# A change to a kernel

A Trainium2 kernel in Tile for eight cores. Each change is traced through the code before it is run; then its result is given, and at the end why.

## The inputs

From the reference program:

~~~python
D_MODEL = 1024
BATCH = 1
SEQ = 256
DEPTH = 2
N_MIXERS = 2
N_SSD_LAYERS = (DEPTH + 1) // 2
N_SC_LAYERS = DEPTH // 2
RMS_EPS = 1e-5
D_FF = 2816
SSD_EXPAND = 2
SSD_D_INNER = SSD_EXPAND * D_MODEL
SSD_HEAD_DIM = 64
SSD_N_HEADS = SSD_D_INNER // SSD_HEAD_DIM
SSD_N_GROUPS = 4
SSD_HEADS_PER_GROUP = SSD_N_HEADS // SSD_N_GROUPS
SSD_D_STATE = 128
SSD_CONV_W = 4
SSD_CHUNK = 128
SSD_CONV_DIM = SSD_D_INNER + 2 * SSD_N_GROUPS * SSD_D_STATE
SSD_IN_DIM = SSD_D_INNER + SSD_CONV_DIM + SSD_N_HEADS
SSD_DT_MIN = 1e-3
SSD_DT_MAX = 1e-1
SC_CONV_W = 3
kernel_name = "hybrid_ssd_shortconv_macaron"
_drawn_inputs = setup_float32
def setup_float32(seed: int = 0) -> dict:
    key = jax.random.key(0)
    ks = jax.random.split(key, 20)
    f32 = jnp.float32
    nrm = lambda k, shape, fan_in: jax.random.normal(k, shape, f32) * (fan_in ** -0.5)
    x = jax.random.normal(ks[0], (BATCH, SEQ, D_MODEL), f32)
    norm_w = 1.0 + 0.01 * jax.random.normal(ks[1], (DEPTH, 3, D_MODEL), f32)
    ffn_w_gate = nrm(ks[2], (DEPTH, 2, D_MODEL, D_FF), D_MODEL)
    ffn_w_up = nrm(ks[3], (DEPTH, 2, D_MODEL, D_FF), D_MODEL)
    ffn_w_down = nrm(ks[4], (DEPTH, 2, D_FF, D_MODEL), D_FF)
    ssd_w_in = nrm(ks[5], (N_SSD_LAYERS, D_MODEL, SSD_IN_DIM), D_MODEL)
    ssd_conv_w = nrm(ks[6], (N_SSD_LAYERS, SSD_CONV_W, SSD_CONV_DIM), SSD_CONV_W)
    ssd_conv_b = 0.01 * jax.random.normal(ks[7], (N_SSD_LAYERS, SSD_CONV_DIM), f32)
    dt0 = jnp.exp(jax.random.uniform(ks[8], (N_SSD_LAYERS, SSD_N_HEADS), f32)
                  * (math.log(SSD_DT_MAX) - math.log(SSD_DT_MIN)) + math.log(SSD_DT_MIN))
    ssd_dt_bias = dt0 + jnp.log(-jnp.expm1(-dt0))
    ssd_a_log = jnp.log(jax.random.uniform(ks[9], (N_SSD_LAYERS, SSD_N_HEADS), f32, 1.0, 16.0))
    ssd_d = 1.0 + 0.1 * jax.random.normal(ks[10], (N_SSD_LAYERS, SSD_N_HEADS), f32)
    ssd_norm_w = 1.0 + 0.01 * jax.random.normal(ks[11], (N_SSD_LAYERS, SSD_D_INNER), f32)
    ssd_w_out = nrm(ks[12], (N_SSD_LAYERS, SSD_D_INNER, D_MODEL), SSD_D_INNER)
    sc_w_in = nrm(ks[13], (N_SC_LAYERS, D_MODEL, 3 * D_MODEL), D_MODEL)
    sc_conv_w = nrm(ks[14], (N_SC_LAYERS, SC_CONV_W, D_MODEL), SC_CONV_W)
    sc_w_out = nrm(ks[15], (N_SC_LAYERS, D_MODEL, D_MODEL), D_MODEL)
    final_norm_w = 1.0 + 0.01 * jax.random.normal(ks[16], (D_MODEL,), f32)
    return {"x": x, "norm_w": norm_w, "ffn_w_gate": ffn_w_gate, "ffn_w_up": ffn_w_up,
            "ffn_w_down": ffn_w_down, "ssd_w_in": ssd_w_in, "ssd_conv_w": ssd_conv_w,
            "ssd_conv_b": ssd_conv_b, "ssd_dt_bias": ssd_dt_bias, "ssd_a_log": ssd_a_log,
            "ssd_d": ssd_d, "ssd_norm_w": ssd_norm_w, "ssd_w_out": ssd_w_out,
            "sc_w_in": sc_w_in, "sc_conv_w": sc_conv_w, "sc_w_out": sc_w_out,
            "final_norm_w": final_norm_w}
def setup_float32(seed=0):
    import zlib
    import numpy as np
    out = dict(_drawn_inputs(seed))
    spreads = {}
    factors = {'norm_w': 2.96,
     'ssd_conv_b': 4.222,
     'ssd_norm_w': 21.238,
     'final_norm_w': 32.724,
     'ssd_d': 8.0}
    for name, (base, spread) in spreads.items():
        noise = np.random.default_rng([zlib.crc32(name.encode()), seed]).standard_normal(out[name].shape)
        drawn = base * np.exp(spread * noise) if base else spread * noise
        out[name] = __import__('jax').numpy.asarray(drawn.astype(out[name].dtype))
    for name, factor in factors.items():
        out[name] = (out[name] * factor).astype(out[name].dtype)
    return out
def setup_inputs():
    return {k: jnp.asarray(v).astype(jnp.bfloat16) for k, v in setup_float32(0).items()}
~~~

## The kernel

This version passes the check below. Parts that the changes do not touch are left out, as marked.

~~~python
from concourse import mybir
import concourse.bass as bass
BF = mybir.dt.bfloat16
F32 = mybir.dt.float32
ALU = mybir.AluOpType
ACTF = mybir.ActivationFunctionType
ET = mybir.EngineType
D = 1024
FL = 352
EPS = 1e-5
SHARD = ("core_a", "core_b", "hbm")
def input_shard_spec():
    return {
        "ffn_w_gate": (None, None, None, SHARD),
        "ffn_w_up": (None, None, None, SHARD),
        "ffn_w_down": (None, None, SHARD, None),
        "ssd_w_out": (None, SHARD, None),
        "ssd_norm_w": (None, SHARD),
        "ssd_dt_bias": (None, SHARD),
        "ssd_a_log": (None, SHARD),
        "ssd_d": (None, SHARD),
        "sc_conv_w": (None, None, SHARD),
        "sc_w_out": (None, SHARD, None),
    }
def kernel(tc, ins, outs):
    nc = tc.nc
    with (
        tc.sbuf_pool(name="wts", bufs=1) as wp,
        tc.sbuf_pool(name="cst", bufs=1) as cp,
        tc.sbuf_pool(name="xch", bufs=1) as xp,
        tc.sbuf_pool(name="wrk", bufs=1) as sp,
        tc.psum_pool(name="ps", bufs=1) as pp,
    ):
        K = Kern(tc, nc, ins, outs, wp, cp, xp, sp, pp)
        K.build()
class Kern:
    def __init__(self, tc, nc, ins, outs, wp, cp, xp, sp, pp):
        self.tc, self.nc, self.ins, self.outs = tc, nc, ins, outs
        self.wp, self.cp, self.xp, self.sp, self.pp = wp, cp, xp, sp, pp
    def after(self, inst, anchors):
        for a in anchors:
            self.tc.add_manual_dep(inst.ins, a.ins.name,
                                   mybir.DependencyInfo(mybir.DependencyClass.Sync, mybir.DependencyReason.SCHED_ONLY),
                                   reason="keep the DMA queues free for the exchanges")
    def alloc(self):
        wp, cp = self.wp, self.cp
        self.wf = {}
        for i in range(4):
            self.wf[i] = (wp.tile([128, 8 * FL + 32], BF, name=f"wg{i}"), wp.tile([128, 8 * FL + 32], BF, name=f"wu{i}"),
                          wp.tile([128, 3, D], BF, name=f"wd{i}"))
        self.w_dt = wp.tile([128, 8, 4], BF, name="w_dt")
        self.w_xi = wp.tile([128, 8, 512], BF, name="w_xi")
        self.w_z = wp.tile([128, 8, 256], BF, name="w_z")
        self.w_so = wp.tile([128, 2, D], BF, name="w_so")
        self.w_sc = wp.tile([128, 8, 384], BF, name="w_sc")
        self.w_sco = wp.tile([128, D], BF, name="w_sco")
        self.stage = cp.tile([48, 128], BF, name="stage")
        self.stage2 = cp.tile([21, 128], BF, name="stage2")
        self.brow = cp.tile([128, 512], BF, name="brow")
        self.h4 = cp.tile([128, 3, 4], BF, name="h4")
        self.fw = cp.tile([128, D], BF, name="fw")
        self.xs = {(h, j): cp.tile([128, D], BF, name=f"xs{h}{j}") for h in range(2) for j in range(2)}
        self.xs_n = {0: 0, 1: 0}
    def ffn_pieces(self, i):
        ins, S = self.ins, self.nc.sync
# ... lines 66 to 78 left out
    def loads_early(self):
        nc, ins, xp = self.nc, self.ins, self.xp
        V = nc.vector
        x = ins["x"]
        self.xin = {h: xp.tile([128, D], BF, name=f"x0_{h}") for h in range(2)}
# ... lines 84 to 139 left out
    def loads_rows(self):
        gpl = (self.pid_pl // 2) * 128
        cw, st, P = self.ins["ssd_conv_w"][0], self.stage2, self.nc.gpsimd
        P.dma_start(out=st[0:8, :], in_=cw[:, bass.ds(self.pid_pl * 256, 256)].rearrange("k (c p) -> k c p", p=128))
        P.dma_start(out=st[8:12, :], in_=cw[:, bass.ds(gpl + 2048, 128)])
        P.dma_start(out=st[12:16, :], in_=cw[:, bass.ds(gpl + 2560, 128)])
        P.dma_start(out=st[16:19, :], in_=self.ins["sc_conv_w"][0])
        P.dma_start(out=st[19:21, :], in_=self.ins["ssd_norm_w"].rearrange("a (m p) -> (a m) p", p=128))
    def release(self, key, anchor):
        for p in self.queue.pop(key, []):
            self.after(p(), anchor)
    def consts_early(self):
        nc, cp = self.nc, self.cp
        V, P = nc.vector, nc.gpsimd
        identf = cp.tile([128, 128], F32, name="identf")
        P.memset(identf[:], 0.0)
        P.affine_select(out=identf[:], in_=identf[:], compare_op=ALU.not_equal, fill=1.0,
                        base=0, pattern=[[-1, 128]], channel_multiplier=1)
        self.ones_b = cp.tile([128, 128], BF, name="ones_b")
        V.memset(self.ones_b[:], 1.0)
        self.ones32 = cp.tile([128, 128], F32, name="ones32")
        V.memset(self.ones32[:], 1.0)
        self.mhalf = cp.tile([128, 1], F32, name="mhalf")
        V.memset(self.mhalf[:], -0.5)
        self.ident = cp.tile([128, 128], BF, name="ident")
        self.ident32 = cp.tile([128, 128], F32, name="ident32")
        self.identf = identf
    def consts_ident(self):
        V = self.nc.vector
        V.tensor_copy(self.ident[:], self.identf[:])
        V.tensor_scalar(self.ident32[:], self.identf[:], 32.0, None, ALU.mult)
    def consts_mid(self):
        nc, cp = self.nc, self.cp
        V, P = nc.vector, nc.gpsimd
        self.sel1 = cp.tile([128, 128], BF, name="sel1")
        self.selh = cp.tile([128, 128], BF, name="selh")
        self.selr = cp.tile([128, 128], BF, name="selr")
        for t in (self.sel1, self.selh, self.selr):
            V.memset(t[:], 0.0)
        with nc.allow_low_precision("one-hot sum"):
            V.tensor_reduce(out=self.sel1[:, 0:16], in_=self.ident.rearrange("p (r t) -> p t r", t=16),
                            axis=mybir.AxisListType.X, op=ALU.add)
        V.tensor_scalar(self.selh[:, 0:16], self.sel1[:, 0:16], 0.5, None, ALU.mult)
        V.tensor_copy(self.selr[:, 0:16], self.ident[:, 0:16])
        self.triu = cp.tile([128, 128], F32, name="triu")
        P.memset(self.triu[:], 1.0)
        P.affine_select(out=self.triu[:], in_=self.triu[:], compare_op=ALU.is_ge, fill=0.0,
                        base=0, pattern=[[1, 128]], channel_multiplier=-1)
        self.mneg = cp.tile([128, 128], BF, name="mneg")
        P.memset(self.mneg[:], 0.0)
        P.affine_select(out=self.mneg[:], in_=self.mneg[:], compare_op=ALU.is_ge, fill=-1e30,
                        base=0, pattern=[[1, 128]], channel_multiplier=-1)
        self.xpad = cp.tile([128, 2, 2, 2, 128], BF, name="xpad")
        self.xapad = cp.tile([128, 2, 2, 128], BF, name="xapad")
        P.memset(self.xpad[:], 0.0)
        P.memset(self.xapad[:], 0.0)
    def consts_norm(self):
        nc, cp = self.nc, self.cp
        ps = self.pp.tile([128, 48], BF, name="msc", tag="R1")
        nc.tensor.transpose(ps[:], self.stage[:], self.ident[0:48, 0:48])
        self.cols = cp.tile([128, 48], F32, name="cols")
        nc.vector.tensor_copy(self.cols[:], ps[:])
        self.nw = self.cols.rearrange("p (i k) -> p i k", k=8)
    def consts_cols(self):
        nc, cp = self.nc, self.cp
        V = nc.vector
        ps = self.pp.tile([128, 22], BF, name="msc2", tag="xt0")
        nc.tensor.transpose(ps[:, 0:21], self.stage2[:], self.ident[0:21, 0:21])
        self.cols2 = cp.tile([128, 24], F32, name="cols2")
        V.tensor_copy(self.cols2[:, 0:21], ps[:, 0:21])
        self.cdx = cp.tile([128, 4, 2, 128], BF, name="cdx")
        self.cdb = cp.tile([128, 4, 2, 128], BF, name="cdb")
        self.cds = cp.tile([128, 3, 128], BF, name="cds")
    def diag_x(self, ks):
        for k in ks:
            for c in range(2):
                self.nc.scalar.activation(self.cdx[:, k, c, :], self.ident[:], ACTF.Copy, scale=self.cols2[:, k * 2 + c:k * 2 + c + 1])
    def diag_b(self):
        for k in range(4):
            for c in range(2):
                self.nc.gpsimd.tensor_scalar(self.cdb[:, k, c, :], self.ident[:], self.cols2[:, 8 + 4 * c + k:9 + 4 * c + k], None, ALU.mult)
    def consts_pool(self):
        P, cp = self.nc.gpsimd, self.cp
        idv = self.identf.rearrange("p (a b t) -> p a b t", b=2, t=16)
        self.pairm = cp.tile([128, 128], BF, name="pairmb")
# ... lines 225 to 227 left out
        self.triub = cp.tile([128, 128], BF, name="triub")
        P.tensor_copy(self.triub[:], self.triu[:])
        self.ntriub = cp.tile([128, 128], BF, name="ntriub")
        P.tensor_scalar(self.ntriub[:], self.triu[:], -1.0, None, ALU.mult)
        self.up = cp.tile([128, 4, 3 + 256], BF, name="up")
        P.memset(self.up[:, :, 0:3], 0.0)
        self.cup = cp.tile([128, 2 + 256], BF, name="cup")
        P.memset(self.cup[:, 0:2], 0.0)
    def consts_ssd(self):
        nc, cp = self.nc, self.cp
        V, A = nc.vector, nc.scalar
        self.h4f = cp.tile([128, 3, 4], F32, name="h4f")
        V.tensor_copy(self.h4f[:], self.h4[:])
        self.dh = cp.tile([128, 4], F32, name="dh")
        V.tensor_scalar(self.dh[:], self.h4f[:, 2, :], 0.5, None, ALU.mult)
        self.na = cp.tile([128, 4], F32, name="na")
        A.activation(self.na[:], self.h4f[:, 1, :], ACTF.Exp)
    def consts_late(self):
        for k in range(3):
            self.nc.vector.tensor_scalar(self.cds[:, k, :], self.ident[:], self.cols2[:, 16 + k:17 + k], None, ALU.mult)
    def scale_wso(self):
        for m in range(2):
            w = self.w_so[:, m, :]
            self.nc.gpsimd.tensor_scalar(w, w, self.cols2[:, 19 + m:20 + m], None, ALU.mult)
    def warm(self, n, tag):
        T = self.nc.tensor
        ps = self.pp.tile([128, 128], F32, name="warm", tag=tag)
        for _ in range(n):
            T.matmul(ps[:], self.ones_b[:], self.ones_b[:], start=True, stop=True)
    def T(self, h, i):
        self.T_sq(h, i)
        self.T_pe(h, i)
        self.T_ev(h, i)
    def T_sq(self, h, i):
        if i > 0:
            self.cc.wait_inc(*self.pend_x.pop(h), acquire=[self.xin[h][:]])
        self.sq_act(h)
        self.sq_inv(h)
    def sq_act(self, h):
        nc, sp = self.nc, self.sp
        self.s1 = sp.tile([128, 1], F32, name="ss1", tag=f"ss1{h}")
        j1 = sp.tile([128, D], BF, name="j1", tag="j1")
        nc.scalar.activation(j1[:], self.xin[h][:], ACTF.Square, accum_out=self.s1[:])
    def sq_inv(self, h):
        nc, sp = self.nc, self.sp
        iv = sp.tile([128, 1], F32, name="inv", tag=f"inv{h}")
        st = sp.tile([128, 1], F32, name="sst", tag=f"sst{h}")
        nc.gpsimd.tensor_scalar(st[:], self.s1[:], float(D * EPS), None, ALU.add)
        nc.gpsimd.tensor_tensor(out=iv[:], in0=st[:], in1=self.mhalf[:], op=ALU.pow)
        self.inv[h] = iv
    def T_pe(self, h, i):
        nc, sp, pp = self.nc, self.sp, self.pp
        xin = self.xin[h]
        pz = pp.tile([128, 2, 128], BF, name="xTz_ps", tag="R0")
        p0 = pp.tile([128, 4, 128], BF, name="xT0_ps", tag="xt0")
        p1 = pp.tile([128, 2, 128], BF, name="xT1_ps", tag="xt1")
        for k in range(8):
            out = pz[:, k, :] if k < 2 else p0[:, k - 2, :] if k < 6 else p1[:, k - 6, :]
            nc.tensor.transpose(out, xin[:, k * 128:(k + 1) * 128], self.ident[:])
        self.tp[h] = (pz, p0, p1)
    def T_ev(self, h, i):
        nc, sp, pp = self.nc, self.sp, self.pp
        xin = self.xin[h]
        pz, p0, p1 = self.tp[h]
        xT = sp.tile([128, 8, 128], BF, name="xT", tag=f"xT{h}")
        for k in (0, 2, 4):
            src = pz[:] if k == 0 else p0[:, k - 2:k, :]
            nc.vector.tensor_tensor(out=xT[:, k:k + 2, :], in0=src,
                                    in1=self.nw[:, i, k:k + 2].unsqueeze(2).to_broadcast([128, 2, 128]), op=ALU.mult)
        for k in (6, 7):
            nc.scalar.activation(xT[:, k, :], p1[:, k - 6, :], ACTF.Copy, scale=self.nw[:, i, k:k + 1])
        self.xT[h] = xT
    def IB(self, h):
        self.IB_dg(h)
        self.IB_mm(h)
    def IB_dg(self, h):
        self.dg = self.sp.tile([128, 128], F32, name="dg", tag="dg")
        self.nc.vector.tensor_scalar(self.dg[:], self.ident32[:], self.inv[h][:], None, ALU.mult)
    def IB_mm(self, h):
        nc, sp, pp = self.nc, self.sp, self.pp
        ib = pp.tile([128, 128], F32, name="ib", tag="xt1")
        nc.tensor.matmul(ib[:], self.ones32[:], self.dg[:], start=True, stop=True)
        ibs = sp.tile([128, 128], F32, name="ibs", tag=f"ibs{h}")
        nc.scalar.copy(ibs[:], ib[:])
        self.ib[h] = ibs
    KO = tuple(range(8))
    def proj(self, out, w, c0, xT):
        for j, k in enumerate(self.KO):
            self.nc.tensor.matmul(out, w[:, k, c0:c0 + 128], xT[:, k, :], start=j == 0, stop=j == 7)
    def fproj(self, out, w, c0, xT):
        for j, k in enumerate(self.KO):
            self.nc.tensor.matmul(out, w[:, k * FL + c0:k * FL + c0 + 128], xT[:, k, :], start=j == 0, stop=j == 7)
    def gate(self, h, f):
        gp = self.pp.tile([128, 3, 128], F32, name="gp", tag="X")
        g = self.wf[f][0]
        self.IB_dg(h)
        for k in range(8):
            if k == 6:
                self.IB_mm(h)
            for m in range(3):
                self.nc.tensor.matmul(gp[:, m, :], g[:, k * FL + m * 128:k * FL + m * 128 + 128], self.xT[h][:, k, :],
                                      start=k == 0 and m == 0, stop=k == 7, skip_group_check=True)
        self.gp = gp
    def silu(self, h):
        nc, sp = self.nc, self.sp
        gs = sp.tile([128, 3, 128], F32, name="gs", tag="gs")
        nc.vector.tensor_tensor(out=gs[:], in0=self.gp[:], in1=self.ib[h].unsqueeze(1).to_broadcast([128, 3, 128]), op=ALU.mult)
        sg = sp.tile([128, 3, 128], F32, name="sg", tag="sg")
        nc.scalar.activation(sg[:], gs[:], ACTF.Silu)
        self.sg[h] = sg
    def upp(self, h, f):
        nc, sp, pp = self.nc, self.sp, self.pp
        u = self.wf[f][1]
        u01 = pp.tile([128, 2, 128], F32, name="u01", tag="Y")
        u2 = pp.tile([128, 128], F32, name="u2", tag="D1")
        for m in range(2):
            self.fproj(u01[:, m, :], u, m * 128, self.xT[h])
        self.fproj(u2[:], u, 256, self.xT[h])
        si = sp.tile([128, 3, 128], F32, name="si", tag="si")
        aT = sp.tile([128, 3, 128], BF, name="aT", tag=f"aT{h}")
        V = nc.vector
        V.tensor_tensor(out=si[:, 0:2, :], in0=self.sg[h][:, 0:2, :], in1=self.ib[h].unsqueeze(1).to_broadcast([128, 2, 128]), op=ALU.mult)
        V.tensor_tensor(out=si[:, 2, :], in0=self.sg[h][:, 2, :], in1=self.ib[h][:], op=ALU.mult)
        V.tensor_tensor(out=aT[:, 0:2, :], in0=u01[:], in1=si[:, 0:2, :], op=ALU.mult)
        V.tensor_tensor(out=aT[:, 2, :], in0=u2[:], in1=si[:, 2, :], op=ALU.mult)
        self.aT[h] = aT
    def down(self, h, f, step):
        aT, wd = self.aT[h], self.wf[f][2]
        self.out_mm([(aT[:, 0, :], wd[:, 0, :]), (aT[:, 1, :], wd[:, 1, :]), (aT[0:96, 2, :], wd[0:96, 2, :])])
    def outproj(self, h, step, pairs, extra=None):
        self.out_mm(pairs)
        self.out_ev(h, step, extra)
    def out_mm(self, pairs):
        nc, pp = self.nc, self.pp
        n = len(pairs)
        self.dp = [pp.tile([128, 512], F32, name=f"dp{j}", tag=f"D{j}") for j in range(2)]
        for j in range(2):
            for q, (a, wt) in enumerate(pairs):
                nc.tensor.matmul(self.dp[j][:], a, wt[:, j * 512:(j + 1) * 512], start=q == 0, stop=q == n - 1)
    def out_ev(self, h, step, extra=None):
        nc, sp = self.nc, self.sp
        w = D + (2 if extra is not None else 0)
        pay = sp.tile([128, D + 2], BF, name="pay", tag=f"pay{h}")[:, 0:w]
        last = [nc.vector.tensor_copy(pay[:, 0:512], self.dp[0][:]),
                nc.scalar.copy(pay[:, 512:1024], self.dp[1][:])]
        if extra is not None:
            ex = extra()
            nc.vector.tensor_copy(pay[:, D:D + 1], ex)
            nc.vector.tensor_tensor(out=pay[:, D + 1:D + 2], in0=ex, in1=pay[:, D:D + 1], op=ALU.subtract)
        rv = self.rbuf[step, h]
        s = self.sems.pop()
        inc = self.cc.remote_dma_broadcast_einops(rv[:], pay, remote_sem=s, rearrange="R (S t) f -> S (R t) f")
        self.pend_r[h] = (s, inc)
        self.release(("send", step, h), last)
    def gnorm(self, h):
        nc, sp, pp = self.nc, self.sp, self.pp
        rv = self.rbuf[1, h]
        self.cc.wait_inc(*self.pend_r.pop(h), acquire=[rv[:]])
        pr = pp.tile([128, 1], F32, name="pr", tag="xt1")
        for e in range(2):
            nc.tensor.matmul(pr[:], self.pairm[:], rv[:, D + e:D + e + 1], start=e == 0, stop=e == 1)
        st = sp.tile([128, 1], F32, name="gst", tag=f"gst{h}")
        nc.vector.tensor_scalar(st[:], pr[:], float(512 * EPS), 1.0 / 512, ALU.add, ALU.mult)
        iv = sp.tile([128, 1], F32, name="giv", tag=f"giv{h}")
        nc.gpsimd.tensor_tensor(out=iv[:], in0=st[:], in1=self.mhalf[:], op=ALU.pow)
        self.giv[h] = iv
    def gsel(self, h):
        self.sels[h] = self.sp.tile([128, 128], BF, name="sels", tag=f"sels{h}")
        self.nc.vector.tensor_scalar(self.sels[h][:], self.sel1[:], self.giv[h][:], None, ALU.mult)
    def red(self, h, step):
        self.red_mm(h, step)
        self.red_ev(h, step)
    def red_pre(self, h, full=False):
        nc, pp = self.nc, self.pp
        xo = self.xs[h, self.xs_n[h]]
        rp1 = pp.tile([128, 512], F32, name="rp1", tag="R1")
        nc.tensor.matmul(rp1[:], self.selr[:], xo[:, 512:1024], start=True, stop=False)
        self.pre[h] = rp1
    def red_mm(self, h, step, act=False):
        nc, pp = self.nc, self.pp
        rv = self.rbuf[step, h]
        sel = self.sel1 if step == 4 else self.selh
        if h not in self.pre:
            self.red_pre(h)
        rp0 = pp.tile([128, 512], F32, name="rp0", tag="R0")
        rp1 = self.pre.pop(h)
        if act:
            nc.tensor.matmul(rp0[:], self.selr[:], self.xs[h, self.xs_n[h]][:, 0:512], start=True, stop=False)
        if step == 1:
            sel = self.sels[h]
        else:
            self.cc.wait_inc(*self.pend_r.pop(h), acquire=[rv[:]])
        nc.tensor.matmul(rp0[:], sel[:], rv[:, 0:512], start=not act, stop=True)
        nc.tensor.matmul(rp1[:], sel[:], rv[:, 512:1024], start=False, stop=True)
        self.rp = (rp0, rp1)
    def red_ev(self, h, step, act=False):
        nc, rp = self.nc, self.rp
        j = self.xs_n[h]
        xo, xn = self.xs[h, j], self.xs[h, 1 - j]
        self.xs_n[h] = 1 - j
        if act:
            a = nc.scalar.copy(xn[0:16, 0:512], rp[0][0:16, :])
        else:
            a = nc.vector.tensor_tensor(out=xn[0:16, 0:512], in0=rp[0][0:16, :], in1=xo[0:16, 0:512], op=ALU.add)
        last = [a, nc.scalar.copy(xn[0:16, 512:1024], rp[1][0:16, :])]
        xb = self.gbuf[step, h]
        s = self.sems.pop()
        inc = self.cc.remote_dma_broadcast_einops(xb[:], xn[0:16, :], remote_sem=s, repeat="R t f -> S (R t) f")
        self.pend_x[h] = (s, inc)
        self.xin[h] = xb
        self.release(("gath", step, h), last)
    def s_dt(self, h):
        nc, sp, pp = self.nc, self.sp, self.pp
        T, xT = nc.tensor, self.xT[h]
        dp = pp.tile([128, 4], F32, name="dtp", tag="D1")
        xb = pp.tile([128, 2, 128], F32, name="xb", tag="R0" if h else "X")
        for k in range(8):
            for m in range(2):
                T.matmul(xb[:, m, :], self.w_xi[:, k, 256 + m * 128:384 + m * 128], xT[:, k, :],
                         start=k == 0 and m == 0, stop=k == 7, skip_group_check=True)
            T.matmul(dp[:], xT[:, k, :], self.w_dt[:, k, :], start=k == 0, stop=k == 7)
        self.xb[h], self.dtp[h] = xb, dp
    def s_xz(self, h):
        pp, xT = self.pp, self.xT[h]
        self.xx[h] = pp.tile([128, 2, 128], F32, name="xx", tag="xt0" if h else "Y")
        self.zp[h] = pp.tile([128, 2, 128], F32, name="zp", tag="D0")
        for m in range(2):
            self.proj(self.xx[h][:, m, :], self.w_xi, m * 128, xT)
        for m in range(2):
            self.proj(self.zp[h][:, m, :], self.w_z, m * 128, xT)
    def s_soft(self, h):
        sp, V, A = self.sp, self.nc.vector, self.nc.scalar
        i32 = sp.tile([128, 1], F32, name="i32", tag=f"i32{h}")
        V.tensor_scalar(i32[:], self.inv[h][:], 32.0, None, ALU.mult)
        dv = sp.tile([128, 4], F32, name="dv", tag=f"dv{h}")
        V.scalar_tensor_tensor(out=dv[:], in0=self.dtp[h][:], scalar=i32[:], in1=self.h4f[:, 0, :], op0=ALU.mult, op1=ALU.add)
        na = sp.tile([128, 4], F32, name="nab", tag=f"nab{h}")
        V.scalar_tensor_tensor(out=na[:], in0=dv[:], scalar=-1.0, in1=dv[:], op0=ALU.mult, op1=ALU.min)
        e1 = sp.tile([128, 4], F32, name="e1", tag=f"e1{h}")
        A.activation(e1[:], na[:], ACTF.Exp)
        l1 = sp.tile([128, 4], F32, name="l1", tag=f"l1{h}")
        A.activation(l1[:], e1[:], ACTF.Ln, bias=1.0)
        self.dvv[h], self.l1[h] = dv, l1
    def s_up(self, h, part):
        lo = 3 + h * 128
        src = self.xx[h] if part == 0 else self.xb[h]
        self.nc.vector.tensor_tensor(out=self.up[:, 2 * part:2 * part + 2, lo:lo + 128], in0=src[:],
                                     in1=self.ib[h].unsqueeze(1).to_broadcast([128, 2, 128]), op=ALU.mult)
    def s_dec(self, h):
        sp, V = self.sp, self.nc.vector
        dt = sp.tile([128, 4], F32, name="dt", tag=f"dt{h}")
        V.scalar_tensor_tensor(out=dt[:], in0=self.dvv[h][:], scalar=0.0, in1=self.l1[h][:], op0=ALU.max, op1=ALU.add)
        ac = sp.tile([128, 4], F32, name="ac", tag=f"ac{h}")
        V.scalar_tensor_tensor(out=ac[:], in0=dt[:], scalar=-1.0, in1=self.na[:], op0=ALU.mult, op1=ALU.mult)
        ah = sp.tile([128, 2, 4], BF, name="ah", tag=f"ah{h}")
        V.tensor_copy(ah[:, 0, :], ac[:])
        V.tensor_tensor(out=ah[:, 1, :], in0=ac[:], in1=ah[:, 0, :], op=ALU.subtract)
        hd = sp.tile([128, 4], F32, name="hd", tag=f"hd{h}")
        V.tensor_scalar(hd[:], dt[:], 0.5, None, ALU.mult)
        self.hd[h], self.ah[h] = hd, ah
    def s_zs(self, h):
        zs = self.sp.tile([128, 2, 128], F32, name="zs", tag=("sct1", "si")[h])
        self.nc.vector.tensor_tensor(out=zs[:], in0=self.zp[h][:], in1=self.ib[h].unsqueeze(1).to_broadcast([128, 2, 128]), op=ALU.mult)
        self.zs[h] = zs
    def s_cum(self, h):
        T, ah = self.nc.tensor, self.ah[h]
        ab = self.pp.tile([128, 4, 128], F32, name="ab", tag="D1" if h else "R1")
        for q in range(4):
            for e in range(2):
                T.matmul(ab[:, q, :], ah[:, e, q:q + 1].to_broadcast([128, 128]), self.triub[:],
                         start=q == 0 and e == 0, stop=False, skip_group_check=True)
        self.abp[h] = ab
    def s_E(self):
        self.E = self.sp.tile([128, 4, 128], BF, name="E", tag="E")
        self.nc.scalar.activation(self.E[:], self.abp[1][:], ACTF.Exp)
    def s_mask(self, h):
        T, ab, ah = self.nc.tensor, self.abp[h], self.ah[h]
        for e in range(2):
            T.matmul(ab[:], self.ntriub[:], ah[:, e, :].unsqueeze(2).to_broadcast([128, 4, 128]), start=False, stop=False, skip_group_check=True)
        T.matmul(ab[:], self.ident[:], self.mneg.unsqueeze(1).to_broadcast([128, 4, 128]), start=False, stop=True, skip_group_check=True)
    def s_bc(self, h):
        T, o = self.nc.tensor, h * 128
        bc = self.pp.tile([128, 2, 128], F32, name="bcp", tag="R0" if h else "X")
        for c in range(2):
            for k in range(4):
                T.matmul(bc[:, c, :], self.cdb[:, k, c, :], self.up[:, 2 + c, o + k:o + k + 128], start=k == 0, stop=False)
            T.matmul(bc[:, c, :], self.brow[:, 256 + c * 128:384 + c * 128], self.ones_b[:], start=False, stop=True)
        self.bcp[h] = bc
    def s_xc(self, h):
        T, o = self.nc.tensor, h * 128
        xc = self.pp.tile([128, 256], F32, name="xc", tag="xt0" if h else "Y")
        for c in range(2):
            for k in range(4):
                T.matmul(xc[:, c * 128:(c + 1) * 128], self.up[:, c, o + k:o + k + 128], self.cdx[:, k, c, :],
                         start=(c == 0 and k == 0), stop=False, skip_group_check=True)
        T.matmul(xc[:], self.ones_b[:], self.brow[:, 0:256], start=False, stop=True, skip_group_check=True)
        self.xc[h] = xc
    def s_act(self, h):
        sp, A = self.sp, self.nc.scalar
        self.bt[h] = sp.tile([128, 2, 128], F32, name="bt", tag=f"bt{h}")
        A.activation(self.bt[h][:], self.bcp[h][:], ACTF.Tanh, scale=0.5)
        self.xt[h] = sp.tile([128, 256], F32, name="xt", tag=f"xt{h}")
        A.activation(self.xt[h][:], self.xc[h][:], ACTF.Tanh, scale=0.5)
        self.Lm[h] = sp.tile([128, 4, 128], BF, name="L", tag=f"L{h}")
        A.activation(self.Lm[h][:], self.abp[h][:], ACTF.Exp)
    def s_zt(self, h):
        self.zt[h] = self.sp.tile([128, 2, 128], F32, name="zt", tag=("gs", "sg")[h])
        self.nc.scalar.activation(self.zt[h][:], self.zs[h][:], ACTF.Tanh, scale=0.5)
    def s_x2(self, h):
        sp, V, P = self.sp, self.nc.vector, self.nc.gpsimd
        V.scalar_tensor_tensor(out=self.B2[:, h], in0=self.bt[h][:], scalar=1.0, in1=self.bcp[h][:], op0=ALU.add, op1=ALU.mult)
        x2 = sp.tile([128, 4, 64], F32, name="x2", tag=("j1", "x2")[h])
        V.scalar_tensor_tensor(out=x2.rearrange("p a b -> p (a b)"), in0=self.xt[h][:], scalar=1.0, in1=self.xc[h][:], op0=ALU.add, op1=ALU.mult)
        for e in range(2):
            V.tensor_tensor(out=self.xpad[:, h, :, e, e * 64:e * 64 + 64], in0=x2[:, e::2, :],
                            in1=self.hd[h][:, e::2].unsqueeze(2).to_broadcast([128, 2, 64]), op=ALU.mult)
        xD = sp.tile([128, 4, 64], BF, name="xD", tag=f"xD{h}")
        P.tensor_tensor(out=xD[:], in0=x2[:], in1=self.dh.unsqueeze(2).to_broadcast([128, 4, 64]), op=ALU.mult)
        if h == 0:
            for e in range(2):
                P.tensor_tensor(out=self.xapad[:, :, e, e * 64:e * 64 + 64], in0=self.xpad[:, 0, :, e, e * 64:e * 64 + 64],
                                in1=self.Lm[0][:, e::2, 127:128].to_broadcast([128, 2, 64]), op=ALU.mult)
        self.xD[h] = xD
    def s_score(self, h):
        nc, sp, pp = self.nc, self.sp, self.pp
        V, A, T = nc.vector, nc.scalar, nc.tensor
        nb = 1 + h
        cbp = pp.tile([128, nb, 128], F32, name="cbp", tag="X")
        for b in range(nb):
            T.matmul(cbp[:, b, :], self.B2[:, b, 0, :], self.B2[:, h, 1, :], start=True, stop=True)
        cb = sp.tile([128, nb, 128], BF, name="cb", tag=f"cb{h}")
        A.activation(cb[:], cbp[:], ACTF.Copy, scale=0.25)
        M = sp.tile([128, 4, 128], BF, name="M", tag=f"M{h}")
        V.tensor_tensor(out=M[:], in0=self.Lm[h][:], in1=cb[:, h, :].unsqueeze(1).to_broadcast([128, 4, 128]), op=ALU.mult)
        if h == 1:
            self.Mo = sp.tile([128, 4, 128], BF, name="Mo", tag="Mo")
            V.tensor_tensor(out=self.Mo[:], in0=self.E[:], in1=cb[:, 0, :].unsqueeze(1).to_broadcast([128, 4, 128]), op=ALU.mult)
        self.M[h] = M
    def s_z2(self, h):
        self.z2[h] = self.sp.tile([128, 2, 128], F32, name="z2", tag=f"bt{h}")
        self.nc.vector.scalar_tensor_tensor(out=self.z2[h][:], in0=self.zt[h][:], scalar=1.0, in1=self.zs[h][:], op0=ALU.add, op1=ALU.mult)
    def s_y(self, h):
        nc, sp, pp = self.nc, self.sp, self.pp
        V, T = nc.vector, nc.tensor
        yp = pp.tile([128, 2, 128], F32, name="yp", tag="Y")
        for p in range(2):
            T.matmul(yp[:, p, :], self.xD[h][:, 2 * p:2 * p + 2, :].rearrange("p a b -> p (a b)"), self.ident[:], start=True, stop=False)
            for e in range(2):
                T.matmul(yp[:, p, :], self.xpad[:, h, p, e, :], self.M[h][:, 2 * p + e, :], start=False, stop=h == 0 and e == 1)
            if h == 1:
                for e in range(2):
                    T.matmul(yp[:, p, :], self.xapad[:, p, e, :], self.Mo[:, 2 * p + e, :], start=False, stop=e == 1)
        gT = sp.tile([128, 2, 128], BF, name="gT", tag=f"gT{h}")
        V.scalar_tensor_tensor(out=gT[:], in0=yp[:], scalar=0.5, in1=self.z2[h][:], op0=ALU.mult, op1=ALU.mult)
        gq = sp.tile([128, 2, 128], BF, name="gq", tag=f"gq{h}")
        V.tensor_tensor(out=gq[:], in0=gT[:], in1=gT[:], op=ALU.mult)
        self.gT[h], self.gq[h] = gT, gq
    def ssd5(self, h):
        T = self.nc.tensor
        gT, gq = self.gT[h], self.gq[h]
        def rowsq():
            sq = self.pp.tile([128, 1], F32, name="sq", tag="R0")
            for p in range(2):
                T.matmul(sq[:], gq[:, p, :], self.ones_b[:, 0:1], start=p == 0, stop=p == 1)
            return sq[:]
        self.outproj(h, 1, [(gT[:, p, :], self.w_so[:, p, :]) for p in range(2)], extra=rowsq)
    def SC_a(self, h):
        pp = self.pp
        self.sc12 = pp.tile([128, 2, 128], F32, name="sc12", tag="X")
        self.sc0 = pp.tile([128, 128], F32, name="sc0", tag="Y")
        self.IB_dg(h)
        for k in range(8):
            if k == 6:
                self.IB_mm(h)
            for m in (1, 2, 0):
                out = self.sc0[:] if m == 0 else self.sc12[:, m - 1, :]
                self.nc.tensor.matmul(out, self.w_sc[:, k, m * 128:m * 128 + 128], self.xT[h][:, k, :],
                                      start=k == 0 and m != 2, stop=k == 7, skip_group_check=True)
    def SC_ev(self, h):
        sp, V, ib = self.sp, self.nc.vector, self.ib[h]
        t1 = sp.tile([128, 2, 128], F32, name="sct1", tag="sct1")
        V.tensor_tensor(out=t1[:], in0=self.sc12[:], in1=ib.unsqueeze(1).to_broadcast([128, 2, 128]), op=ALU.mult)
        V.tensor_tensor(out=self.cup[:, 2 + h * 128:2 + h * 128 + 128], in0=t1[:, 0, :], in1=t1[:, 1, :], op=ALU.mult)
        self.bg = sp.tile([128, 128], F32, name="sct0", tag="sct0")
        V.tensor_tensor(out=self.bg[:], in0=self.sc0[:], in1=ib[:], op=ALU.mult)
    def SC_b(self, h, o, i):
        nc, sp, pp = self.nc, self.sp, self.pp
        c0 = h * 128
        vp = pp.tile([128, 128], F32, name="vp", tag="X")
        for k in range(3):
            nc.tensor.matmul(vp[:], self.cds[:, k, :], self.cup[:, c0 + k:c0 + k + 128], start=k == 0, stop=k == 2)
        bv = sp.tile([128, 128], BF, name="bv", tag="bv")
        nc.vector.tensor_tensor(out=bv[:], in0=vp[:], in1=self.bg[:], op=ALU.mult)
        self.out_mm([(bv[:], self.w_sco[:])])
        self.then_T(h, 4, o, i, late=i == 4)
    def final(self, h):
        nc, sp = self.nc, self.sp
        V, P = nc.vector, nc.gpsimd
        xin = self.xin[h]
        C = 576
        self.cc.wait_inc(*self.pend_x.pop(h), acquire=[xin[:]])
        s1 = sp.tile([128, 1], F32, name="ss1", tag=f"ss1{h}")
        s2 = sp.tile([128, 1], F32, name="ss2", tag=f"ss2{h}")
        j1 = sp.tile([128, D], BF, name="j1", tag="j1")
        nc.scalar.activation(j1[:, 0:C], xin[:, 0:C], ACTF.Square, accum_out=s1[:])
        V.scalar_tensor_tensor(out=j1[:, C:], in0=xin[:, C:], scalar=1.0, in1=xin[:, C:],
                               op0=ALU.mult, op1=ALU.mult, accum_out=s2[:])
        xl = sp.tile([128, 8, 128], BF, name="xl", tag="xT0").rearrange("p a b -> p (a b)").bitcast(F32)
        xr = sp.tile([128, 8, 128], BF, name="xr", tag="xT1").rearrange("p a b -> p (a b)").bitcast(F32)
        P.tensor_tensor(out=xr[:, 0:384], in0=xin[:, 640:1024], in1=self.fw[:, 640:1024], op=ALU.mult)
        st = sp.tile([128, 1], F32, name="sst", tag=f"sst{h}")
        V.tensor_scalar(st[:], s1[:], s2[:], float(D * EPS), ALU.add, ALU.add)
        iv = sp.tile([128, 1], F32, name="inv", tag=f"inv{h}")
        P.tensor_tensor(out=iv[:], in0=st[:], in1=self.mhalf[:], op=ALU.pow)
        V.tensor_tensor(out=xl, in0=xin[:, 0:512], in1=self.fw[:, 0:512], op=ALU.mult)
        V.tensor_tensor(out=xr[:, 384:512], in0=xin[:, 512:640], in1=self.fw[:, 512:640], op=ALU.mult)
        y = sp.tile([128, D + 2], BF, name="yo", tag=f"pay{h}")[:, 0:D]
        V.tensor_scalar(y[:, 0:512], xl, iv[:], None, ALU.mult)
        nc.scalar.activation(y[:, 640:1024], xr[:, 0:384], ACTF.Copy, scale=iv[:])
        V.tensor_scalar(y[:, 512:640], xr[:, 384:512], iv[:], None, ALU.mult)
        rows = slice(h * 128, (h + 1) * 128)
        nc.sync.dma_start(out=self.outs[0][0, rows, 0:512], in_=y[:, 0:512])
        (nc.scalar if h else nc.sync).dma_start(out=self.outs[0][0, rows, 512:1024], in_=y[:, 512:1024])
    def build(self):
        tc, nc, xp = self.tc, self.nc, self.xp
        self.rbuf, self.gbuf = {}, {}
        self.xT, self.inv, self.ib, self.sg, self.aT = {}, {}, {}, {}, {}
        self.pend_r, self.pend_x = {}, {}
        self.pre = {}
        self.tp, self.ab, self.L, self.dv = {}, {}, {}, {}
        for n in ("hd ah gT gq xb dtp xx zp dvv l1 zs zt abp bcp xc bt xt Lm xD M z2 giv sels").split():
            setattr(self, n, {})
        shared = []
        for st in range(6):
            for h in range(2):
                w = D + (2 if st == 1 else 0)
                self.rbuf[st, h] = xp.tile([128, w], BF, name=f"rb{st}{h}")
                self.gbuf[st, h] = xp.tile([128, D], BF, name=f"gb{st}{h}")
# ... lines 666 to 672 left out
    def program(self):
        nc = self.nc
        A = nc.scalar
        self.consts_early()
        self.loads_early()
        A.preload_act_table_set("silu_and_others")
        self.warm(22, "X")
        self.consts_norm()
# ... lines 681 to 683 left out
        self.consts_mid()
        self.gate(0, 0)
        self.T(1, 0)
        self.consts_pool()
        self.B2 = self.cp.tile([128, 2, 2, 128], BF, name="B2")
# ... lines 689 to 691 left out
        self.out_ev(0, 0)
        self.gate(1, 0)
        self.red_mm(0, 0)
        self.silu(1)
        self.red_ev(0, 0)
        self.upp(1, 0)
        self.consts_cols()
        self.down(1, 0, 0)
        self.T_sq(0, 1)
        self.out_ev(1, 0)
        self.T_pe(0, 1)
        self.red_pre(1)
        self.T_ev(0, 1)
        self.diag_b()
        A.preload_act_table_set("natural_log_exp_and_others")
        self.consts_ssd()
        self.IB_dg(0)
        self.diag_x((0, 1))
        self.s_dt(0)
        self.IB_mm(0)
        self.red_mm(1, 0)
        self.s_soft(0)
        self.red_ev(1, 0)
        self.s_xz(0)
        self.s_up(0, 1)
        self.s_dec(0)
        self.s_up(0, 0)
        self.s_cum(0)
        self.s_zs(0)
        self.diag_x((2, 3))
        self.T_sq(1, 1)
        self.s_bc(0)
        self.s_xc(0)
        self.s_mask(0)
        self.T_pe(1, 1)
        self.T_ev(1, 1)
        self.s_dt(1)
        self.IB(1)
        self.s_soft(1)
        self.s_xz(1)
        A.preload_act_table_set("exp_and_others")
        self.scale_wso()
        self.s_act(0)
        self.s_zt(0)
        self.s_dec(1)
        self.s_up(1, 1)
        self.s_cum(1)
        self.s_up(1, 0)
        self.s_bc(1)
        self.s_x2(0)
        self.s_score(0)
        self.s_E()
        self.s_z2(0)
        self.s_xc(1)
        self.s_mask(1)
        self.s_zs(1)
        self.s_y(0)
        self.s_act(1)
        self.s_zt(1)
        self.s_x2(1)
        self.ssd5(0)
        self.s_score(1)
        self.s_z2(1)
        self.s_y(1)
        A.preload_act_table_set("silu_and_others")
        self.gnorm(0)
        self.ssd5(1)
        self.gsel(0)
        self.red(0, 1)
        self.gnorm(1)
        self.gsel(1)
        self.T_sq(0, 2)
        self.red(1, 1)
        self.T_pe(0, 2)
        self.T_ev(0, 2)
        self.gate(0, 1)
        self.silu(0)
        self.upp(0, 1)
        self.down(0, 1, 2)
        self.then_T(0, 2, 1, 2)
        self.ffn(1, 1, 2)
        self.consts_late()
# ... lines 774 to 785 left out
        self.ffn(0, 3, 5)
        nc.vector.tensor_scalar(self.fw[:], self.fw[:], 32.0, None, ALU.mult)
        self.ffn(1, 3, 5)
        self.final(0)
        self.red(1, 5)
        self.final(1)
    def ffn(self, h, f, st):
        o = 1 - h
        prev = st - 1 if h == 0 else st
        self.gate(h, f)
        self.red_mm(o, prev)
        self.silu(h)
        self.red_ev(o, prev)
        self.upp(h, f)
        self.down(h, f, st)
        self.then_T(h, st, o, prev + 1)
    def then_T(self, h, st, o, i, late=False):
        if i < 6:
            if late:
                self.out_ev(h, st)
                self.T_sq(o, i)
            else:
                self.T_sq(o, i)
                self.out_ev(h, st)
            self.T_pe(o, i)
            self.red_pre(h)
            self.T_ev(o, i)
        else:
            self.out_ev(h, st)
~~~

## The check

Each version is built for the chip and then run in the instruction-level simulator with its race detector on. The run must end, and the outputs must be finite and agree with the reference within bounds. A version can fail by a data race, a semaphore race, a deadlock, NaN or inf, wrong values, a read of memory that it has not written, or a refusal by the build. The simulator fills memory that was never written with NaN and refuses most reads of bytes that still belong to an earlier tile. Tile gives a tile its slot at its first write; tiles of one tag take their slots in the order in which the code first writes them, while other ready work may be reordered; a deadlock over slots is found when the kernel is built. The race detector takes semaphore waits and drains, with what follows from them, as order. Queue order serves between TensorE's matmuls and transposes, except in the row-tile case below; on another engine it does not order a compute instruction's write after an earlier compute instruction's read, whatever the distance. It also counts as data races, when nothing orders them, two engines on one PSUM bank and 32-partition quadrant, reads included; two matmuls from different row tiles of one tiling mode into one bank and quadrant; and two Pool instructions in which different Q7 cores both read or both write the same 16 partitions, the cores being counted from each operand's start partition. A wait on an engine's compute instruction covers its earlier compute instructions. Most reads of SBUF or PSUM bytes last written under another tensor's name are refused, padding included.

## Change 1, to the kernel above

~~~diff
--- before.py
+++ after.py
@@ -213,7 +213,7 @@
     def diag_x(self, ks):
         for k in ks:
             for c in range(2):
-                self.nc.scalar.activation(self.cdx[:, k, c, :], self.ident[:], ACTF.Copy, scale=self.cols2[:, k * 2 + c:k * 2 + c + 1])
+                self.nc.vector.tensor_scalar(self.cdx[:, k, c, :], self.ident[:], self.cols2[:, k * 2 + c:k * 2 + c + 1], None, ALU.mult)
     def diag_b(self):
         for k in range(4):
             for c in range(2):
@@ -248,7 +248,7 @@
     def scale_wso(self):
         for m in range(2):
             w = self.w_so[:, m, :]
-            self.nc.gpsimd.tensor_scalar(w, w, self.cols2[:, 19 + m:20 + m], None, ALU.mult)
+            self.nc.vector.tensor_scalar(w, w, self.cols2[:, 19 + m:20 + m], None, ALU.mult)
     def warm(self, n, tag):
         T = self.nc.tensor
         ps = self.pp.tile([128, 128], F32, name="warm", tag=tag)
@@ -355,15 +355,17 @@
         aT, wd = self.aT[h], self.wf[f][2]
         self.out_mm([(aT[:, 0, :], wd[:, 0, :]), (aT[:, 1, :], wd[:, 1, :]), (aT[0:96, 2, :], wd[0:96, 2, :])])
     def outproj(self, h, step, pairs, extra=None):
-        self.out_mm(pairs)
+        self.out_mm(pairs, extra)
         self.out_ev(h, step, extra)
-    def out_mm(self, pairs):
+    def out_mm(self, pairs, extra=None):
         nc, pp = self.nc, self.pp
         n = len(pairs)
         self.dp = [pp.tile([128, 512], F32, name=f"dp{j}", tag=f"D{j}") for j in range(2)]
         for j in range(2):
             for q, (a, wt) in enumerate(pairs):
                 nc.tensor.matmul(self.dp[j][:], a, wt[:, j * 512:(j + 1) * 512], start=q == 0, stop=q == n - 1)
+            if j == 0 and extra is not None:
+                self.ex = extra()
     def out_ev(self, h, step, extra=None):
         nc, sp = self.nc, self.sp
         w = D + (2 if extra is not None else 0)
@@ -371,7 +373,7 @@
         last = [nc.vector.tensor_copy(pay[:, 0:512], self.dp[0][:]),
                 nc.scalar.copy(pay[:, 512:1024], self.dp[1][:])]
         if extra is not None:
-            ex = extra()
+            ex = self.ex
             nc.vector.tensor_copy(pay[:, D:D + 1], ex)
             nc.vector.tensor_tensor(out=pay[:, D + 1:D + 2], in0=ex, in1=pay[:, D:D + 1], op=ALU.subtract)
         rv = self.rbuf[step, h]
@@ -447,14 +449,15 @@
                          start=k == 0 and m == 0, stop=k == 7, skip_group_check=True)
             T.matmul(dp[:], xT[:, k, :], self.w_dt[:, k, :], start=k == 0, stop=k == 7)
         self.xb[h], self.dtp[h] = xb, dp
-    def s_xz(self, h):
+    def s_x(self, h):
         pp, xT = self.pp, self.xT[h]
         self.xx[h] = pp.tile([128, 2, 128], F32, name="xx", tag="xt0" if h else "Y")
-        self.zp[h] = pp.tile([128, 2, 128], F32, name="zp", tag="D0")
         for m in range(2):
             self.proj(self.xx[h][:, m, :], self.w_xi, m * 128, xT)
+    def s_z(self, h):
+        self.zp[h] = self.pp.tile([128, 2, 128], F32, name="zp", tag="D0")
         for m in range(2):
-            self.proj(self.zp[h][:, m, :], self.w_z, m * 128, xT)
+            self.proj(self.zp[h][:, m, :], self.w_z, m * 128, self.xT[h])
     def s_soft(self, h):
         sp, V, A = self.sp, self.nc.vector, self.nc.scalar
         i32 = sp.tile([128, 1], F32, name="i32", tag=f"i32{h}")
@@ -491,7 +494,7 @@
         self.zs[h] = zs
     def s_cum(self, h):
         T, ah = self.nc.tensor, self.ah[h]
-        ab = self.pp.tile([128, 4, 128], F32, name="ab", tag="D1" if h else "R1")
+        ab = self.pp.tile([128, 4, 128], F32, name="ab", tag="R1")
         for q in range(4):
             for e in range(2):
                 T.matmul(ab[:, q, :], ah[:, e, q:q + 1].to_broadcast([128, 128]), self.triub[:],
@@ -538,16 +541,18 @@
         V.scalar_tensor_tensor(out=self.B2[:, h], in0=self.bt[h][:], scalar=1.0, in1=self.bcp[h][:], op0=ALU.add, op1=ALU.mult)
         x2 = sp.tile([128, 4, 64], F32, name="x2", tag=("j1", "x2")[h])
         V.scalar_tensor_tensor(out=x2.rearrange("p a b -> p (a b)"), in0=self.xt[h][:], scalar=1.0, in1=self.xc[h][:], op0=ALU.add, op1=ALU.mult)
+        self.x2[h] = x2
+        self.xD[h] = xD = sp.tile([128, 4, 64], BF, name="xD", tag=f"xD{h}")
+        P.tensor_tensor(out=xD[:], in0=x2[:], in1=self.dh.unsqueeze(2).to_broadcast([128, 4, 64]), op=ALU.mult)
+    def s_xp(self, h):
+        V, P = self.nc.vector, self.nc.gpsimd
         for e in range(2):
-            V.tensor_tensor(out=self.xpad[:, h, :, e, e * 64:e * 64 + 64], in0=x2[:, e::2, :],
+            V.tensor_tensor(out=self.xpad[:, h, :, e, e * 64:e * 64 + 64], in0=self.x2[h][:, e::2, :],
                             in1=self.hd[h][:, e::2].unsqueeze(2).to_broadcast([128, 2, 64]), op=ALU.mult)
-        xD = sp.tile([128, 4, 64], BF, name="xD", tag=f"xD{h}")
-        P.tensor_tensor(out=xD[:], in0=x2[:], in1=self.dh.unsqueeze(2).to_broadcast([128, 4, 64]), op=ALU.mult)
         if h == 0:
             for e in range(2):
                 P.tensor_tensor(out=self.xapad[:, :, e, e * 64:e * 64 + 64], in0=self.xpad[:, 0, :, e, e * 64:e * 64 + 64],
                                 in1=self.Lm[0][:, e::2, 127:128].to_broadcast([128, 2, 64]), op=ALU.mult)
-        self.xD[h] = xD
     def s_score(self, h):
         nc, sp, pp = self.nc, self.sp, self.pp
         V, A, T = nc.vector, nc.scalar, nc.tensor
@@ -586,7 +591,7 @@
         T = self.nc.tensor
         gT, gq = self.gT[h], self.gq[h]
         def rowsq():
-            sq = self.pp.tile([128, 1], F32, name="sq", tag="R0")
+            sq = self.pp.tile([128, 1], F32, name="sq", tag="xt1")
             for p in range(2):
                 T.matmul(sq[:], gq[:, p, :], self.ones_b[:, 0:1], start=p == 0, stop=p == 1)
             return sq[:]
@@ -655,7 +660,7 @@
         self.pend_r, self.pend_x = {}, {}
         self.pre = {}
         self.tp, self.ab, self.L, self.dv = {}, {}, {}, {}
-        for n in ("hd ah gT gq xb dtp xx zp dvv l1 zs zt abp bcp xc bt xt Lm xD M z2 giv sels").split():
+        for n in ("hd ah x2 gT gq xb dtp xx zp dvv l1 zs zt abp bcp xc bt xt Lm xD M z2 giv sels").split():
             setattr(self, n, {})
         shared = []
         for st in range(6):
@@ -696,6 +701,7 @@
         self.red_ev(0, 0)
         self.upp(1, 0)
         self.consts_cols()
+        self.diag_x((0, 1))
         self.down(1, 0, 0)
         self.T_sq(0, 1)
         self.out_ev(1, 0)
@@ -706,67 +712,69 @@
         A.preload_act_table_set("natural_log_exp_and_others")
         self.consts_ssd()
         self.IB_dg(0)
-        self.diag_x((0, 1))
         self.s_dt(0)
         self.IB_mm(0)
         self.red_mm(1, 0)
+        self.diag_x((2, 3))
         self.s_soft(0)
         self.red_ev(1, 0)
-        self.s_xz(0)
+        self.s_x(0)
+        self.s_z(0)
         self.s_up(0, 1)
         self.s_dec(0)
         self.s_up(0, 0)
-        self.s_cum(0)
         self.s_zs(0)
-        self.diag_x((2, 3))
         self.T_sq(1, 1)
-        self.s_bc(0)
-        self.s_xc(0)
-        self.s_mask(0)
         self.T_pe(1, 1)
         self.T_ev(1, 1)
         self.s_dt(1)
         self.IB(1)
         self.s_soft(1)
-        self.s_xz(1)
         A.preload_act_table_set("exp_and_others")
+        self.s_cum(0)
+        self.s_bc(0)
+        self.s_xc(0)
+        self.s_mask(0)
         self.scale_wso()
         self.s_act(0)
         self.s_zt(0)
         self.s_dec(1)
         self.s_up(1, 1)
+        self.s_x(1)
+        self.s_x2(0)
+        self.s_score(0)
+        self.s_xp(0)
+        self.s_z2(0)
         self.s_cum(1)
         self.s_up(1, 0)
+        self.s_E()
+        self.s_y(0)
         self.s_bc(1)
-        self.s_x2(0)
-        self.s_score(0)
-        self.s_E()
-        self.s_z2(0)
+        self.s_mask(1)
+        self.ssd5(0)
         self.s_xc(1)
-        self.s_mask(1)
+        self.s_z(1)
+        self.s_act(1)
+        self.s_x2(1)
+        self.s_xp(1)
         self.s_zs(1)
-        self.s_y(0)
-        self.s_act(1)
+        self.s_score(1)
         self.s_zt(1)
-        self.s_x2(1)
-        self.ssd5(0)
-        self.s_score(1)
+        self.gnorm(0)
         self.s_z2(1)
         self.s_y(1)
-        A.preload_act_table_set("silu_and_others")
-        self.gnorm(0)
-        self.ssd5(1)
         self.gsel(0)
         self.red(0, 1)
-        self.gnorm(1)
-        self.gsel(1)
-        self.T_sq(0, 2)
-        self.red(1, 1)
-        self.T_pe(0, 2)
-        self.T_ev(0, 2)
+        A.preload_act_table_set("silu_and_others")
+        self.ssd5(1)
+        self.T(0, 2)
+        self.gate(0, 1)
         self.gate(0, 1)
         self.silu(0)
+        self.gnorm(1)
         self.upp(0, 1)
+        self.gsel(1)
+        self.red(1, 1)
         self.down(0, 1, 2)
         self.then_T(0, 2, 1, 2)
         self.ffn(1, 1, 2)
~~~

### Trace

1. The diff, hunk by hunk.
   - `diag_x`: ScalarE to VectorE, writes `cdx`, reads `ident` and `cols2`.
   - `scale_wso`: Pool to VectorE, in place on `w_so`.
   - `outproj`/`out_mm`/`out_ev`: `extra()` runs between the D0 and D1 groups, result in `self.ex`.
   - `s_xz` splits into `s_x` (Y or xt0) and `s_z` (D0).
   - `s_cum(1)`: bank tag D1 to R1.
   - `s_x2` splits into `s_x2` and `s_xp`; new dict `x2`.
   - `rowsq`: tag R0 to xt1.
   - `build`: `x2` added to the dict names.
   - `program`: `diag_x` moved up, the SSD section reordered, `gnorm`/`gsel`/`red` moved, and `self.gate(0, 1)` now appears twice.

2. Are the new VectorE operands legal? `self.nc.vector.tensor_scalar(self.cdx[:, k, c, :], self.ident[:], self.cols2[...], None, ALU.mult)` has a bf16 SBUF tensor and an fp32 [128,1] scalar, all starting at partition 0. `scale_wso` has equal input and output patterns, so no partial overlap arises. The Trainium skill's page on VectorE allows a [P,1] scalar read at its own dtype. Legal.

3. Is `cols2` written before the moved `diag_x((0, 1))`? `consts_cols` stands directly before it; it writes `cols2[:, 0:21]` and creates `cdx`. Indices for k=0..3, c=0..1 run 0..7, and `scale_wso` reads 19 and 20. All lie below 21. `diag_x((2, 3))` precedes `s_xc(0)`, the first reader of `cdx`. Every read has its writer.

4. Does `self.ex` come from the right call? `outproj` passes `extra` to both functions; `out_mm` sets `self.ex` after j=0, and `out_ev` uses it at once. `down` and `SC_b` call `out_mm(pairs)` with `extra=None`, and their `out_ev` takes none. The `sq` group sits in another bank than D0 and D1, so its `start` clears no open sum.

5. PSUM slots with `bufs=1`: does any tile get an access after its successor's first write? Each tag, from `s_dt(0)` on:
   - X: `xb0` (read by `s_up(0,1)`), `bcp0` (last read by `s_x2(0)`), `cbp` of `s_score(0)`, `cbp` of `s_score(1)`, then `gp`, `gp`. Each last read precedes the next write.
   - Y: `xx0` (read by `s_up(0,0)`), `xc0` (`s_act(0)`, `s_x2(0)`), `yp0`, `yp1`, then `u01`. `s_y(0)` follows `s_x2(0)`.
   - D0: `zp0` (read by `s_zs(0)`), `dp0` of `ssd5(0)` (read by its `out_ev`), `zp1` from `s_z(1)`, read by `s_zs(1)`, then `dp0` of `ssd5(1)`. In order.
   - D1: `dtp0` (`s_soft(0)`), `dtp1` (`s_soft(1)`), `dp1`, `dp1`, `u2`. In order.

6. R1 is a tag with a changed user. `rp1` of `red_mm(1, 0)` is read by `red_ev(1,0)`. `ab0` is written by `s_cum(0)` and `s_mask(0)` and read by `s_act(0)`. `s_cum(1)` stands later than `s_act(0)`. `ab1` is read by `s_E`, closed by `s_mask(1)`, and read by `s_act(1)`; only then does `red(0, 1)` call `red_pre(0)`. No `red_pre` falls between, and `pre[1]` was popped by `red_mm(1, 0)`. No cycle.
   `s_E` must read the unmasked sum: `s_cum(1)`, `s_E`, `s_mask(1)` keep that order, and the PSUM page permits a synchronised read in mid group; Tile orders the following matmul after the read.

7. R0: `rp0`, `pz` of `T_pe(1,1)` (read by `T_ev(1,1)`), `xb1`, read by `s_up(1,1)`, `bcp1` from `s_bc(1)` (read by `s_act(1)`, `s_x2(1)`), `rp0` of `red(0,1)`, `pz` of `T(0,2)`, `rp0` of `red(1,1)`. In order.
   xt0: `p0` of `T_pe(1,1)`, `xx1` from `s_x(1)`, read by `s_up(1,0)`, `xc1` from `s_xc(1)`, read by `s_x2(1)`, `p0` of `T(0,2)`. In order.
   xt1: `ib` of `IB_mm(0)`, `p1` of `T_pe(1,1)` (read by `T_ev(1,1)`), `ib` of `IB(1)`, `sq` of `ssd5(0)`, `pr` of `gnorm(0)`, `sq` of `ssd5(1)`, `p1` of `T(0,2)`, `ib` twice, `pr` of `gnorm(1)`. Each is read before the next write. PSUM slots are settled.

8. SBUF tags. `x2[0]` takes `j1` and now lives until `s_xp(0)`; the next `j1` is in `T_sq(0,2)`, far later. `z2` takes `bt{h}`; `bt[0]` ends in `s_x2(0)` before `s_z2(0)`, and `bt[1]` in `s_x2(1)` before `s_z2(1)`. `zs[1]` takes `si`, last read by `s_z2(1)`, before `upp(0, 1)` needs `si`. `zt[1]` in `sg` is read by `s_z2(1)`, before `silu(0)`. `xT1` is read by the late `s_z(1)`, before `T_ev(1, 2)`. `ibs1` is read by `s_zs(1)`, before the next `IB_mm(1)`. All close.

9. Dataflow of the reordered pieces. `s_xp(0)` needs `hd[0]` (`s_dec(0)`) and `Lm[0]` (`s_act(0)`), both earlier. `s_y(0)` reads `xD[0]`, `xpad`, `M[0]`, `z2[0]`: all earlier. `s_bc(1)` reads `up[:, 2 + c, 128 + k : 256 + k]`, columns 128 to 258; `s_up(0,1)` wrote 3..130 and `s_up(1,1)` 131..258. `s_xc(1)` has the same need from `s_up(0,0)` and `s_up(1,0)`, both earlier. `s_score(1)` uses `self.E`, `B2[:, 0]`, `B2[:, 1]`; the last comes from `s_x2(1)`. `s_y(1)` reads `xapad` from `s_xp(0)` and `Mo`. `s_zs(1)` follows `s_z(1)`, and `s_zt(1)` follows `s_zs(1)`.

10. Does the doubled `self.gate(0, 1)` alter a value? The first run fills `gp`, which nothing reads; its release needs only its matmuls. The second takes the slot, and its matmul with `start=k == 0 and m == 0` clears the bank, so m=1 and m=2 overwrite; 384 fp32 are 1536 bytes of 2048. `IB_dg(0)` and `IB_mm(0)` repeat with the same `inv[0]`; `ib[0]` becomes an equal copy. `warm` likewise writes a tile that nothing reads. The repetition costs time only.

11. Exchanges. Formerly the order was send(0), send(1), gather(0), gather(1); now it is send(0), gather(0), send(1), gather(1). Each `wait_inc` pops after its send: `gnorm(0)` after `ssd5(0)`, `gnorm(1)` after `ssd5(1)`, `T(0, 2)` after `red(0, 1)`, `T_sq(1, 2)` after `red(1, 1)`. All cores issue alike, and each waited send precedes its wait, so no ring of waits forms. The number of `sems.pop()` calls is unchanged; how `sems` was filled is left out.

12. Activation tables. `s_soft(1)` (Exp, Ln) precedes the `exp_and_others` preload; Tanh and Exp of both halves fall before the silu preload. `s_E` is in that span too. The set matches the functions.

13. `release` issues queued weight loads. `gate(0, 1)` and `upp(0, 1)` now precede `red_ev(1, 1)`, hence the release of `("gath", 1, 1)`. Could a piece of `wf[1]` hang there? Then its read would come before its load. The queue's contents are in left-out lines (`ffn_pieces`, `loads_early`), so this stays undecided. `w_so` and `w_z` are read after the same releases as formerly.

14. Weighing. No printed line shows a fault: slots, producers, groups and waits all hold. The riskiest new access is the `s_cum(1)` write into R1, closed by `s_act(0)` standing before it, with `red(0, 1)` after `s_act(1)`. The hidden load queue is the remaining doubt. The forecast is that the version runs and agrees with the reference, with one wasted gate product.

Verdict before the run: it passes the check (chance of passing: 80 in 100).

### Result

The version passed the check.

## Why change 1 passed

A near version deadlocked:

~~~text
concourse.bass_interp.DeadlockException: Deadlock detected!
Tile sq_869 (needed by I-870, InstMatmult from kernel.py::596) is waiting for a slot of tag 'R0' of pool 'ps' (bufs=1); all of that tag's slots are held by bcp_851.
If the tiles on a line above must be live at the same time, raise bufs= for their tag or give some of them another tag.
Core 0, ins I-871, InstMatmult from kernel.py::596 deadlocked waiting for instruction I-870, InstMatmult from kernel.py::596 to start in instruction I-871
Core 0, ins I-872, InstMatmult from kernel.py::366 deadlocked waiting for instruction I-871, InstMatmult from kernel.py::596 to start in instruction I-872
[cut]
~~~

From that version to this one:

~~~diff
--- before.py
+++ after.py
@@ -495,5 +495,5 @@
     def s_cum(self, h):
         T, ah = self.nc.tensor, self.ah[h]
-        ab = self.pp.tile([128, 4, 128], F32, name="ab", tag="D1" if h else "R1")
+        ab = self.pp.tile([128, 4, 128], F32, name="ab", tag="R1")
         for q in range(4):
             for e in range(2):
@@ -592,5 +592,5 @@
         gT, gq = self.gT[h], self.gq[h]
         def rowsq():
-            sq = self.pp.tile([128, 1], F32, name="sq", tag="R0")
+            sq = self.pp.tile([128, 1], F32, name="sq", tag="xt1")
             for p in range(2):
                 T.matmul(sq[:], gq[:, p, :], self.ones_b[:, 0:1], start=p == 0, stop=p == 1)
~~~

The likeliest place to break was the move of `ssd5(0)` ahead of `s_act(1)` and `s_x2(1)`, with `s_bc(1)` still before it. From `s_bc(1)` until `s_x2(1)`, `bcp1` owns R0. A tile needed in between must use another tag.

This version gives `sq` the tag `xt1`. Its earlier holder, `ib` of `IB(1)`, is emptied by `nc.scalar.copy(ibs[:], ib[:])`, well before. `ab` of half 1 uses R1, whose holder `ab0` is last read by `s_act(0)`; `s_act(1)` then reads `ab1` before `red(0, 1)` needs R1.

In the near version `sq` kept R0. The message names it: `sq_869` waits for R0, held by `bcp_851`. The readers that would free it stand after `ssd5(0)`, whose later matmul I-872 waits behind I-871. Its D1 tag for `ab1` likely gave a second cycle: `dp1` of `ssd5(0)` needs D1 before `s_act(1)` has read `ab1`. Not run separately.

Before the change R0 and D1 were safe, because `s_act(1)` and `s_x2(1)` preceded `ssd5(0)`.

The deciding rule is given with the check and borne out by the message: tiles of one tag take slots in code order, so with `bufs=1` the old tile's last read must be able to run first.

On a chip. No chip run of this version is shown, and a pass in the simulator leaves that open.

The trace in hindsight. The forecast was right. Steps 5 to 7 decided it: they list each bank's users in the new order, with `sq` in xt1 and `ab1` in R1. Step 14 named the R1 write as the riskiest; the retag of `sq`, which the near version's message concerns, was closed in step 7 without being singled out.

Step 13 is loosely false in "`w_so` and `w_z` are read after the same releases as formerly": that holds for their first reads, but `s_z(1)` now also follows the release of `("send", 1, 0)`, and `ssd5(1)` also that of `("gath", 1, 0)`. The difference is harmless.

Step 13's doubt over `wf[1]` rested on left-out lines; the pass settles it for the simulator. Step 11 left the filling of `sems` open; the pass settles that too.

To carry over. When a change moves a consumer stage ahead of the readers of a tile in a one-slot PSUM tag, list that tag's tiles in the new code order and check that each tile's last reader stands before the next tile's first write, helper tiles such as a row sum included.
